# A change to a kernel

A Trainium2 kernel in raw Bass. Each change is traced through the code before it is run; then its result is given, and at the end why.

## The inputs

From the reference program:

~~~python
D_MODEL = 1024
BATCH = 1
SEQ = 256
DEPTH = 1
N_HEADS = 8
HEAD_DIM = 64
ATTN_WIDTH = N_HEADS * HEAD_DIM
KV_RANK = 128
IDX_HEADS = 8
IDX_DIM = 64
TOPK_MAX = 256
Q_BLOCK = 128
CHUNK = 128
GMLP_GROUPS = 4
GMLP_GROUP_DIM = 128
GMLP_WIDTH = GMLP_GROUPS * GMLP_GROUP_DIM
NUM_BUCKETS = 32
MAX_DISTANCE = 128
N_GROUPS = 4
EXPERTS_PER_GROUP = 8
N_EXPERTS = N_GROUPS * EXPERTS_PER_GROUP
TOP_K_INNER = 2
D_FF_EXPERT = 256
EPS = 1e-6
IN_SIZES = (ATTN_WIDTH, KV_RANK, IDX_HEADS * IDX_DIM, IDX_DIM, IDX_HEADS, GMLP_WIDTH, GMLP_WIDTH, D_MODEL, D_MODEL)
IN_COLS = ATTN_WIDTH + KV_RANK + IDX_HEADS * IDX_DIM + IDX_DIM + IDX_HEADS + 2 * GMLP_WIDTH + 2 * D_MODEL
DEPTH_2 = 2
D_RG = D_MODEL
RG_HEADS = 8
RG_HEAD_DIM = D_RG // RG_HEADS
D_ML = D_MODEL
ML_HEADS = 4
ML_HEAD_DIM = D_ML // ML_HEADS
D_MIX = D_RG + D_ML
D_IN = 2 * D_RG + 3 * D_ML
CONV_WIDTH = 4
RG_C = 8.0
ML_CHUNK = 128
_drawn_inputs = setup_inputs
def setup_inputs(seed=0):
    out = dict(first_inputs(seed))
    for name, value in second_inputs(seed + 1).items():
        if name != "x":
            out[name + "_2"] = value
    return out
def setup_inputs(seed=0):
    import zlib
    import numpy as np
    out = dict(_drawn_inputs(seed))
    spreads = {}
    factors = {'kv_norm_g': 4.859,
     'ln_v_g': 8.0,
     'ln_v_b': 8.0,
     'b_spatial': 8.0,
     'norm2_g': 3.461,
     'router_group_b': 3.947,
     'router_expert_b': 3.647,
     'final_norm_g': 5.505,
     'norm_g_2': 8.0,
     'rg_conv_b_2': 6.334,
     'rg_w_a_2': 3.06,
     'rg_b_a_2': 8.0,
     'rg_b_x_2': 8.0,
     'ml_conv_b_2': 8.0,
     'ml_w_if_2': 8.0,
     'ml_norm_g_2': 8.0,
     'final_g_2': 2.854}
    for name, (base, spread) in spreads.items():
        noise = np.random.default_rng([zlib.crc32(name.encode()), seed]).standard_normal(out[name].shape)
        drawn = base * np.exp(spread * noise) if base else spread * noise
        out[name] = __import__('jax').numpy.asarray(drawn.astype(out[name].dtype))
    for name, factor in factors.items():
        out[name] = (out[name] * factor).astype(out[name].dtype)
    return out
~~~

## The kernel

This version passes the check below. Parts that the changes do not touch are left out, as marked.

~~~python
from contextlib import ExitStack
import numpy as np
import concourse.bass as bass
from concourse import mybir
F32 = mybir.dt.float32
ALU = mybir.AluOpType
ACT = mybir.ActivationFunctionType
AX = mybir.AxisListType
P = 128
T = 256
TT = T // P
D = 1024
KB = D // P
# ... lines 14 to 19 left out
EXPERTS = EG * EPG
FF = 256
EPS = 1e-6
LAYERS = 2
MLH, MLD = 4, 256
# ... lines 25 to 27 left out
VW = MLD + 1
CW = 256
RING = 6
# ... lines 31 to 35 left out
for kind in SEQUENCE:
    G = 4 if kind in "QL" else 2
    first = {"Q": 0, "S": FIXED_LIGHT, "H": FIXED, "L": FIXED + HEAVY}[kind] + G * len([k for k, _, _ in UNITS if k == kind])
    UNITS.append((kind, len(LOAD_RANKS), G))
    LOAD_RANKS += range(first, first + G)
NU = len(UNITS)
assert sorted(LOAD_RANKS) == list(range(EXPERTS))
# ... lines 43 to 48 left out
MASKED, TAKEN = -1e38, -3e38
SCALE = HD ** -0.5
# ... lines 51 to 57 stand in the diff
ADA_FIRST, ADA_POOL = 2, 6
EARLY_LOADS = (14, 18, 22, 41, 42, 43, 44, 45, 48)
def pieces_of_first():
    left = [("ada", l, j) for l in range(LAYERS) for j in range(3 * D // CW)]
# ... lines 62 to 67 left out
    for j in range(4):
        tags.append(("out", j))
        for _ in range((1, 1, 2, 0)[j]):
            tags.append(left.pop(0))
    assert not left
    return tags
def pieces_of_layer(l):
    tags = [("in2", l, j * CW) for j in range(4)] + [("rg", l)]
    tags += [("in2", l, c + j * CW) for c in (D, 2 * D) for j in range(4)]
    tags += [("in2", l, 3 * D + j * CW) for j in range(2)]
    tags += [("ml", l, n) for n in ("ml_w_q_2", "ml_w_k_2", "ml_w_v_2")]
    tags += [("in2", l, 3 * D + j * CW) for j in range(2, 4)]
    tags += [("in2", l, 4 * D + j * CW) for j in range(4)]
    tags += [("out2", l, kh, j) for kh, j in OUT_ORDER]
    return tags
LOG1P = [1.0 / k for k in (17, 15, 13, 11, 9, 7, 5, 3)]
class Banks:
    def __init__(self, banks, done, free):
        self.banks, self.done, self.free = banks, done, free
        self.put, self.got, self.names = 0, 0, {}
    def acquire(self, pe, name=None):
        n = self.put
        self.put += 1
        self.names[name] = n + 1
        if n >= len(self.banks):
            pe.wait_ge(self.free, n + 1 - len(self.banks))
        return self.banks[n % len(self.banks)]
    def take(self, eng):
        n = self.got
        self.got += 1
        eng.wait_ge(self.done, n + 1)
        return self.banks[n % len(self.banks)]
    def upto(self, name):
# ... lines 101 to 106 stand in the diff
    def skip(self, sem, n):
        self.count[sem.name] = self.count.get(sem.name, 0) + n
    def __call__(self, ins, sem=None):
        sem = sem or self.sem
        n = self.count.get(sem.name, 0) + 1
        self.count[sem.name] = n
        ins.then_inc(sem, 1)
        self.eng.wait_ge(sem, n)
def build(nc, a, out):
    with ExitStack() as ctx:
        def sb(name, shape):
            return ctx.enter_context(nc.sbuf_tensor(name, shape, F32))
        def sem(name):
            return ctx.enter_context(nc.semaphore(name))
        psum = [ctx.enter_context(nc.psum_tensor(f"bank{i}", [P, 512], F32)) for i in range(8)]
        ring = [sb(f"ring{i}", [P, KB * CW]) for i in range(RING)]
        x = sb("x", [P, TT, D])
        hT = sb("hT", [P, KB, T])
        tmp = sb("tmp", [P, 2048])
        rxp = sb("rxp", [P, KB * XW])
        mxp = sb("mxp", [P, KB * XW])
        s0, s1, s2, s3, s4 = (sb(f"s{i}", [P, MLH * 2 * VW]) for i in range(5))
        z0, z1, s5, s6, s7 = (sb(n, [P, 2048]) for n in ("z0", "z1", "s5", "s6", "s7"))
        vaug_t = sb("vaug", [P, TT * MLH * VW])
        w4 = sb("w4", [P, 1024])
        gateB = sb("gateB", [P, D])
        oth_t = sb("oth", [P, 2048])
        ident = sb("ident", [P, P])
# ... lines 135 to 141 left out
        colM = sb("colM", [P, LAYERS, 16])
        small = sb("small", [P, 64])
# ... lines 144 to 149 left out
        rdiag = sb("rdiag", [P, TT, P])
# ... lines 151 to 163 left out
        squares = s6[:, :].rearrange("p (t d) -> p t d", t=TT)
# ... lines 165 to 205 left out
        hgT = z0[:, 0:KB * P].rearrange("p (b s) -> p b s", b=KB)
        he = z0[:, 1024:1024 + FF]
        heTs = z0[:, 1024 + FF:1024 + 2 * FF].rearrange("p (b s) -> p b s", b=2)
        thgs = z0[:, 1024 + 2 * FF:1024 + 3 * FF]
        sg = z0[:, 1024 + 3 * FF:2048]
        ye = z1[:, 0:D]
# ... lines 212 to 214 left out
        part_sq = small[:, 48:48 + 4 * TT]
        hTd = tmp[:, :].rearrange("p (b t) -> p b t", b=KB)
# ... lines 217 to 226 left out
        upto = mxp[:, 352:352 + P]
# ... lines 228 to 230 left out
        gfin = gateB
# ... lines 232 to 235 left out
        rxc, thr, thi, aa, tl = v8(s0), v8(s1), v8(s2), v8(s3), v8(s4)
        zr, zm = v8(z0), v8(z1)
        mc, mqT, mkT = v8(s5), v8(s6), v8(s7)
# ... lines 239 to 248 stand in the diff
        bd = s4[0:MLH, 0:4 * T].rearrange("p (c h t) -> p c h t", c=TT, h=MLH)
        stb0 = tmp[:, 256:256 + 2 * T].rearrange("p (b t) -> p b t", b=2)
        stb1 = tmp[:, 1032:1032 + 2 * P].rearrange("p (b t) -> p b t", b=2)
        vaug = vaug_t[:, :].rearrange("p (t h c) -> p t h c", t=TT, h=MLH)
        oth = oth_t[:, :].rearrange("p (t c) -> p t c", t=TT)
        hh = s3[:, 0:2048].rearrange("p (t c) -> p t c", t=TT)
        ymT = v8(s4)
        gatescr = nc.dram_tensor("gate_scratch", (LAYERS, KB, P), F32)
        gatescr_ap = gatescr.ap() if hasattr(gatescr, "ap") else gatescr
        def bcast(ap, n):
            return bass.AP(ap.tensor, ap.offset, [[0, P], [1, n]])
# ... lines 260 to 265 stand in the diff
        S = {n: sem(n) for n in (
            "x_loaded", "xT_first", "xT_second", "sq_a", "sq_v", "hT_ready", "rows_loaded", "small_loaded", "attn_loaded", "c_loaded", "ada_scaled", "epsc_ready", "rel_loaded", "const_ready", "rowsL_loaded",
            "ssq_ready", "root_wanted", "root_ready", "xn_ready", "bias_loaded",
# ... lines 269 to 273 left out
            "row_wanted", "row_ready", "hq_ready",
            "sp_wanted", "sp_ready", "csil_tanh", "ln_loaded",
            "norm2_loaded", "routed", "most_ready", "slots_ready", "gather_done", "gather_ready", "combT_done",
            "combT_ready", "ye_ready", "mixed", "heT_done", "heT_ready", "down_half",
# ... lines 278 to 284 stand in the diff
        NB1 = len(first)
# ... lines 286 to 291 stand in the diff
        moe_slots = [RING + i for i in (7, 8, 6, 0, 2, 3, 1, 4, 5)] + [(NB1 + i) % RING for i in range(RING)] + \
            [RING + i for i in (9, 10, 11)]
        NM = len(moe_slots)
        N_PIECES = NB1 + 3 * EXPERTS + len(tail)
        slot = [n % RING for n in range(NB1)] + [moe_slots[m % NM] for m in range(3 * EXPERTS)] + \
            [(NB1 + t) % RING for t in range(len(tail))]
        fill_value, filled = [], [0] * len(slots_of)
        for n in range(N_PIECES):
            filled[slot[n]] += 16
            fill_value.append(filled[slot[n]])
        expert_chunk, expert_order = {}, []
        for _, j0, G in UNITS:
            for c in range(3):
                for j in range(j0, j0 + G):
                    expert_chunk[j, c] = E0 + len(expert_order)
                    expert_order.append((j, c))
        def ada_done(n):
            if ADA_FIRST <= n < ADA_FIRST + ADA_POOL:
                return S["ada_summed"], n + 1 - ADA_FIRST
            return S["ada_summed_v"], n + 1 - (ADA_POOL if n >= ADA_FIRST else 0)
        chunk_free = []
        @block.tensor
        def _(pe):
            state = {"n": 0, "free": 0, "ada": 0}
            def chunk(k=None):
                n = state["n"]
                state["n"] += 1
                pe.wait_ge(slot_full[slot[n]], fill_value[n])
                return slots_of[slot[n]]
            def tr(dst, src, k=P):
                return pe.transpose(dst, src, ident[0:k, 0:k])
            def projT(w, m, rhs, pool, name=None, nk=KB, k0=0, tag=None):
                b = pool.acquire(pe, name)
# ... lines 325 to 331 left out
            def used(pool=A, mm=None):
                if mm is None:
                    chunk_free.append((pool.done, pool.put))
                else:
                    state["free"] += 1
                    mm.then_inc(chunk_used, 1)
                    chunk_free.append((chunk_used, state["free"]))
# ... lines 339 to 343 left out
            pe.wait_ge(S["ident_ready"], 1)
# ... lines 345 to 439 left out
            for h in range(HEADS + 1):
# ... lines 441 to 450 left out
                if h >= 1:
# ... lines 452 to 458 left out
                    tr(b[:, 2 * P:3 * P], pn[1][:, P:2 * P]).then_inc(A.done, 1)
# ... lines 460 to 487 left out
            def turn_x(pool, j, tiles):
                pe.wait_ge(C.free, C.upto(f"xo{j}{tiles[-1]}"))
# ... lines 490 to 539 left out
            def loaded(j, c):
                n = expert_chunk[j, c]
                pe.wait_ge(slot_full[slot[n]], fill_value[n])
# ... lines 543 to 642 left out
            pe.wait_ge(A.free, A.put)
# ... lines 644 to 660 left out
            with pe.Else():
# ... lines 662 to 675 left out
                tr(psum[2][:, 0:P], ident[:, :]).then_inc(S["mixed"], 4 * NU - 4)
# ... lines 677 to 683 left out
            for l in range(LAYERS):
# ... lines 685 to 688 left out
                for tt in range(TT):
                    pe.wait_ge(S["diag_ready"], TT * l + tt + 1)
# ... lines 691 to 785 left out
                def z_job():
# ... lines 787 to 790 left out
                    if m % 2:
                        used()
# ... lines 793 to 795 left out
                b = B.acquire(pe, f"cols{l}")
                for n, (r, o) in enumerate(((2, 0), (2, P), (3, 0), (3, P))):
                    mm = tr(b[:, n * MLH:(n + 1) * MLH], rows[:, r, o:o + P], MLH)
                mm.then_inc(B.done, 1)
                def spread(c):
                    pe.wait_ge(S["bd_ready"], TT * l + c + 1)
                    b = B.acquire(pe, f"E{l}{c}")
# ... lines 803 to 805 left out
                def scores(h):
                    b = B.acquire(pe, f"St{l}{h}")
# ... lines 808 to 814 left out
                for h in range(MLH):
# ... lines 816 to 820 left out
                    b = B.acquire(pe, f"nm{l}0{h}")
                    pe.matmul(b[:, 0:VW], stb0[:, h % 2, 0:P], vaug[:, 0, h, :], start=True, stop=True).then_inc(B.done, 1)
                    b = B.acquire(pe, f"nm{l}1{h}")
                    pe.matmul(b[:, 0:VW], stb0[:, h % 2, P:T], vaug[:, 0, h, :], start=True, stop=False)
# ... lines 825 to 855 stand in the diff
            for hf in range(2):
# ... lines 857 to 859 left out
            def load(n, src):
                i = slot[n]
                if i in last_on:
                    sp.wait_ge(*chunk_free[last_on[i]])
                last_on[i] = n
                sp.dma_start(slots_of[i][:, :], src).then_inc(slot_full[i], 16)
            def expert_part(e, c):
                return a[("w_gate", "w_up", "w_down")[c]][0, e].rearrange("(p k) c -> p (k c)", p=P)
            overlaid = {RING: ((B.done, B.upto("S71")),), RING + 1: ((A.done, A.upto("o7")),),
# ... lines 869 to 871 left out
                        RING + 11: ((S["ada_summed"], ADA_POOL), (S["ada_summed_v"], ADA_CHUNKS - ADA_POOL),
                                    (B.free, B.upto("gm3")))}
            ids, early = {}, []
            def load_expert(n):
                j, c = expert_order[n]
                if n < NM:
                    for sem_value in overlaid.get(slot[E0 + n], ()):
                        sp.wait_ge(*sem_value)
                load(E0 + n, expert_part(ids.get(j, j), c))
            for n in range(NB1):
# ... lines 882 to 884 left out
                if n in EARLY_LOADS:
                    load_expert(len(early))
                    early.append(n)
# ... lines 888 to 897 left out
            sp.wait_ge(S["out_ready"], 1)
            sp.dma_start(out[0, 0:P, :], xf[:, 0, :]).then_inc(S["x_stored"], 16)
            sp.wait_ge(S["out_ready"], 2)
            sp.dma_start(out[0, P:T, 0:512], xf[:, 1, 0:512]).then_inc(S["x_stored"], 16)
            sp.wait_ge(S["x_stored"], 48)
        @block.scalar
        def _(act):
# ... lines 905 to 907 left out
            def roots(view):
                roots_n["n"] += 1
                act.wait_ge(S["root_wanted"], roots_n["n"])
                step(f(view, view, ACT.Sqrt), S["root_ready"])
# ... lines 912 to 929 left out
            act.dma_start(csb, bcast(a["c_2"][0], D)).then_inc(S["c_loaded"], 16)
# ... lines 931 to 990 left out
            for h in range(HEADS + 1):
                gate_job()
                if h < HEADS:
                    for tt in range(TT):
# ... lines 995 to 999 left out
                        step(f(prob[h % 2][tt][:, 0:ns], sc[:, tt, 0:ns], ACT.Exp, bias=rt[:, tt:tt + 1],
                               accum_out=rt[:, 2 + tt:3 + tt]), S["p_ready"])
# ... lines 1002 to 1012 left out
            def part_squares(j, tt):
                act.wait_ge(C.free, C.upto(f"xo{j}{tt}"))
                step(f(squares_r, x[:, tt, j * CW:(j + 1) * CW], ACT.Square,
                       accum_out=part_sq[:, 4 * tt + j:4 * tt + j + 1]), S["ssq_ready"])
# ... lines 1017 to 1035 left out
            def gathered(u):
# ... lines 1037 to 1041 left out
                f(combT[:, u % 2, :], psum[2][:, 0:T], ACT.Copy).then_inc(S["combT_ready"], 1)
            def unit(u):
                _, j0, G = UNITS[u]
                act.wait_ge(S["gu_done"], j0 + G)
                f(thgs, psum[3][:, 0:FF], ACT.Tanh, scale=0.5).then_inc(S["tanh_gate"], 1)
                act.wait_ge(S["heT_done"], u + 1)
                f(heTs, psum[3][:, 0:2 * P].rearrange("p (b s) -> p b s", b=2), ACT.Copy).then_inc(S["heT_ready"], 1)
                if u + 1 < NU:
                    gathered(u + 1)
                for hf in range(2):
# ... lines 1052 to 1055 left out
                    f(ye[:, hf * 512:(hf + 1) * 512], psum[5 + hf][:, :], ACT.Copy).then_inc(S["ye_ready"], 1)
            def gate_tanh(e):
# ... lines 1058 to 1060 left out
                f(thg[:, e % 2, :], psum[e % 2][:, :], ACT.Tanh, scale=0.5).then_inc(S["tanh_gate"], 1)
# ... lines 1062 to 1071 left out
            for n, (tt, lo, hi) in enumerate(((0, 0, D), (1, 0, 512), (1, 512, D))):
                act.wait_ge(S["xg_out"], n + 2)
# ... lines 1074 to 1087 stand in the diff
                    act.wait_ge(S["turn_done"], 4 * l + kb // 2 + 1)
                    c = (kb % 2) * T
                    step(f(hT[:, kb, :], psum[4 + kb // 2][:, c:c + T], ACT.Identity, scale=gs[:, kb:kb + 1],
                           bias=adac[:, l, kb:kb + 1]), S["turned_a"])
                if l == 0:
                    roots(small[:, 6:8])
# ... lines 1094 to 1097 left out
                act.dma_start(gateB[:, :], bcast(gatescr_ap[l].rearrange("k p -> (k p)"), D)).then_inc(S["gate_loaded"], 16)
                for h in range(KB):
                    b = A.take(act)
                    if h == 0:
                        act.wait_ge(S["mod_ready"], l + 1)
                    step(f(thr[:, h, :], b[:, 0:T], ACT.Tanh, scale=0.5, bias=hb[:, l, h:h + 1]))
                    step(f(thi[:, h, :], b[:, T:2 * T], ACT.Tanh, scale=0.5, bias=hb[:, l, KB + h:KB + h + 1]), A.free)
                for h in range(KB):
                    step(f(aa[:, h, :], thr[:, h, :], ACT.Exp, scale=n4[:, 1, h:h + 1], bias=n4[:, 1, h:h + 1]))
                    step(f(tl[:, h, :], thr[:, h, :], ACT.Tanh, scale=n4[:, 0, h:h + 1], bias=n4[:, 0, h:h + 1]),
                         S["rg_gate"])
                def silu_part(dst, th_dst, name):
                    for m in range(KB):
                        b = A.take(act)
                        step(f(dst[:, m, :], b[:, 0:T], ACT.Copy))
# ... lines 1113 to 1136 left out
                for tt in range(TT):
                    for hp in range(2):
                        b = A.take(act)
                        step(f(vaug[:, tt, 2 * hp:2 * hp + 2, 0:MLD], b[:, :].rearrange("p (h c) -> p h c", h=2),
                               ACT.Copy), A.free)
                act.wait_ge(S["rg_done"], l + 1)
                for h in range(MLH):
                    b = A.take(act)
                    step(f(mvT[:, 2 * h:2 * h + 2, :], b[:, :].rearrange("p (m t) -> p m t", m=2), ACT.Copy), A.free)
# ... lines 1146 to 1152 left out
                def z_job():
                    m = z_left.pop(0)
                    b = A.take(act)
                    step(f(zm[:, m, :], b[:, 0:T], ACT.Copy))
                    if m >= 2:
                        act.wait_ge(S["zm_ready"], l * KB + m - 1)
# ... lines 1159 to 1166 left out
                    step(f(decay0[:, h, :], decay0[:, h, :], ACT.Exp, bias=cols[:, 2, h:h + 1]), S["exps_ready"])
                    step(f(eh, eh, ACT.Exp, bias=cols[:, 3, h:h + 1]), S["exps_ready"])
                while z_left:
                    z_job()
                act.wait_ge(S["zm_ready"], (l + 1) * KB)
                step.skip(A.free, 8)
                A.got += 8
                for h in range(MLH):
                    for c in range(TT):
                        act.wait_ge(B.free, B.upto(f"nm{l}{c}{h}"))
                        step(f(mth[:, 0, :], hh[:, c, h * MLD:(h + 1) * MLD], ACT.Square,
                               accum_out=small[:, 16 + c * MLH + h:17 + c * MLH + h]), S["ssq_ready"])
                roots(small[:, 24:32])
                layer_squares(l)
            act.wait_ge(S["root_out"], TT * LAYERS)
            act.wait_ge(S["xf_ready"], 8)
            step(f(xf[:, 1, 512:D], xf[:, 1, 512:D], ACT.Copy, scale=small[:, 3:4]), S["out_ready_a"])
            act.dma_start(out[0, P:T, 512:D], xf[:, 1, 512:D]).then_inc(S["x_stored"], 16)
        @block.vector
        def _(v):
            step = Chain(v, s_dve)
            tsc, stt, tten = v.tensor_scalar, v.scalar_tensor_tensor, v.tensor_tensor
            roots_n = {"n": 0, "ssq": 0}
            def rstd(dst, src, scale, signal=None):
                roots_n["n"] += 1
                step(tsc(dst, src, scale, EPS, ALU.mult, ALU.add), S["root_wanted"])
                v.wait_ge(S["root_ready"], roots_n["n"])
                step(v.reciprocal(dst, dst), signal)
            def log1p(dst, e, y, t):
                step(tsc(t, e, 2.0, None, ALU.add))
# ... lines 1197 to 1199 left out
                step(tsc(dst, t, LOG1P[0], None, ALU.mult))
# ... lines 1201 to 1203 left out
                step(tsc(dst, dst, 2.0, None, ALU.mult))
# ... lines 1205 to 1216 left out
            def ada_sums(count):
                for n in range(ada["n"], ada["n"] + count):
                    c = ada_chunks[n]
                    v.wait_ge(slot_full[c % RING], fill_value[c])
# ... lines 1221 to 1223 left out
                    step(stt(w[:, D:2 * D], w[:, D:2 * D], 0.5, csb, ALU.mult, ALU.mult,
                             accum_out=adac[:, l, 2 * j + 1:2 * j + 2]), S["ada_summed_v"])
# ... lines 1226 to 1330 left out
            v.wait_ge(S["ssq_ready"], roots_n["ssq"])
# ... lines 1332 to 1429 left out
            def modulation(l):
                mod = adac[:, l, :]
                if l == 0:
                    v.wait_ge(S["ada_summed"], ADA_POOL)
# ... lines 1434 to 1442 left out
            def act_own(u):
                v.wait_ge(S["tanh_gate"], u + 1)
                stt(sg, thgs, 1.0, psum[3][:, 0:FF], ALU.add, ALU.mult).then_inc(S["silu_ready"], 1)
# ... lines 1446 to 1449 left out
            def mix_add(u):
                for r in range(4):
# ... lines 1452 to 1455 left out
                    tten(xs, psum[MIX_BANKS[r]][:, :], xs, ALU.add).then_inc(S["down_out"], 2)
            def gu(e, par):
                v.wait_ge(S["tanh_gate"], e + 1)
                stt(sga, thg[:, par, :], 1.0, psum[par][:, :], ALU.add, ALU.mult).then_inc(S["silu_ready"], 1)
# ... lines 1460 to 1513 left out
            v.wait_ge(S["ssq_ready"], roots_n["ssq"])
# ... lines 1515 to 1521 left out
            def tile_rstd(tt):
                v.wait_ge(S["ssq_ready"], roots_n["ssq"] + 7 + tt)
                step(v.tensor_reduce(small[:, 2 + tt:3 + tt], part_sq[:, 4 * tt:4 * tt + 4], AX.X, ALU.add))
                rstd(small[:, 2 + tt:3 + tt], small[:, 2 + tt:3 + tt], 1.0 / D, S["root_out"])
            for l in range(LAYERS):
# ... lines 1527 to 1574 left out
                step(tsc(rows[:, 2, :], rows[:, 1, :], -1.0, None, ALU.mult))
# ... lines 1576 to 1578 left out
                step(stt(rows[:, 1, :], rows[:, 1, :], 0.0, rows[:, 4, :], ALU.min, ALU.subtract))
                step(v.tensor_tensor_scan(rows[:, 7, :], onesr[:, 0:1].broadcast_to([MLH, T]), rows[:, 1, :], 0.0, ALU.mult,
                                          ALU.add))
                step(tten(rows[:, 3, :], rows[:, 0, :], rows[:, 7, :], ALU.subtract))
                step(v.tensor_tensor_scan(rows[:, 4, :], rows[:, 3, :], rows[:, 3, :], 0.0, ALU.max, ALU.max))
                step(tsc(rows[:, 5, :], rows[:, 4, :], -1.0, None, ALU.mult))
# ... lines 1585 to 1590 left out
                step(tsc(oth_t[:, :], oth_t[:, :], 1.0, None, ALU.add))
                z_left = list(range(KB))
                def z_job():
                    m = z_left.pop(0)
                    v.wait_ge(A.free, A.upto(f"mz{l}{m}"))
                    step(stt(zm[:, m, :], zth[m % 2], 1.0, zm[:, m, :], ALU.add, ALU.mult), S["zm_ready"])
                b = B.take(v)
                step(v.tensor_copy(cols[:, :, :], b[:, 0:16].rearrange("p (n h) -> p n h", n=4)), B.free)
                late = later[:, :].unsqueeze(1).broadcast_to([P, MLH, P])
                b = B.take(v)
                step(tten(decay0[:, :, 0:P], b[:, :].rearrange("p (h t) -> p h t", h=MLH), late, ALU.add), B.free)
                b = B.take(v)
                step(v.tensor_copy(decay0[:, :, P:T], b[:, :].rearrange("p (h t) -> p h t", h=MLH)))
                step(tten(decay1, b[:, :].rearrange("p (b i t) -> p b i t", b=2, i=2),
# ... lines 1605 to 1610 stand in the diff
                    step(stt(stb0[:, h % 2, :], b[:, 0:T], MLD ** -0.5, decay0[:, h, :], ALU.mult, ALU.mult))
                    step(stt(stb1[:, h % 2, :], b[:, T:T + P], MLD ** -0.5, decay1[:, h // 2, h % 2, :], ALU.mult, ALU.mult),
                         B.free)
                weigh(0)
                for h in range(MLH):
                    if h + 1 < MLH:
                        weigh(h + 1)
                    for c in range(TT):
                        b = B.take(v)
                        step(tsc(rt[:, 0:1], b[:, MLD:VW], -1.0, None, ALU.mult))
                        step(stt(rt[:, 0:1], rt[:, 0:1], cols[:, c, h:h + 1], b[:, MLD:VW], ALU.max, ALU.max))
                        step(v.reciprocal(rt[:, 1:2], rt[:, 0:1]))
                        step(stt(hh[:, c, h * MLD:(h + 1) * MLD], b[:, 0:MLD], rt[:, 1:2],
# ... lines 1624 to 1629 stand in the diff
                step(tsc(small[:, 24:32], small[:, 24:32], 0.25, None, ALU.mult))
                for c in range(TT):
                    for h in range(MLH):
                        hv = hh[:, c, h * MLD:(h + 1) * MLD]
# ... lines 1634 to 1663 stand in the diff
            step = Chain(g, s_pool)
            step(g.memset(epsc[:, :], EPS), S["epsc_ready"])
            step(g.memset(allone[:, :], 1.0), S["ident_ready"])
            step(g.memset(ident[:, :], 0.0))
            step(g.affine_select(out=ident[:, :], in_=ident[:, :], compare_op=ALU.not_equal, fill=1.0, base=0,
# ... lines 1669 to 1672 left out
            g.wait_ge(slot_full[slot[0]], fill_value[0])
# ... lines 1674 to 1679 left out
            g.dma_start(colL[:, :, :], a["col_layers"].rearrange("p (l n) -> p l n", l=LAYERS)) \
                .then_inc(S["rowsL_loaded"], 16)
            g.dma_start(colM[:, :, :], a["col_ml"].rearrange("p (l n) -> p l n", l=LAYERS)) \
                .then_inc(S["rowsL_loaded"], 16)
            g.dma_start(bias, a["bias_by_distance"].rearrange("p (h j) -> p h j", h=HEADS)).then_inc(S["rel_loaded"], 16)
            g.dma_start(wsT, a["spatial_T"].rearrange("j (g i) -> j g i", g=GROUPS)).then_inc(S["ws_loaded"], 16)
# ... lines 1686 to 1689 left out
            g.dma_start(norm2, bcast(a["norm2_g"][0], D)).then_inc(S["norm2_loaded"], 16)
            g.dma_start(wif[:, :, :, :], a["if_cols"].rearrange("p (l k g) -> p l k g", l=LAYERS, k=24)) \
                .then_inc(S["gate_b_loaded"], 16)
            g.dma_start(bif[:, :, :], a["if_b"].rearrange("h (l k) -> h l k", l=LAYERS)).then_inc(S["gate_b_loaded"], 16)
# ... lines 1694 to 1721 left out
            def ada_sums(count):
                for n in range(ADA_FIRST + ada["n"], ADA_FIRST + ada["n"] + count):
                    c = ada_chunks[n]
                    g.wait_ge(slot_full[c % RING], fill_value[c])
                    w = ring[c % RING][:, :].rearrange("p (i d) -> p i d", i=2)
                    step(g.tensor_tensor(w, w, csb.unsqueeze(1).broadcast_to([P, 2, D]), ALU.mult), S["ada_scaled"])
# ... lines 1728 to 1732 left out
            g.wait_ge(S["ws_loaded"], 16)
# ... lines 1734 to 1737 left out
            g.dma_start(gfin[:, :], bcast(a["final_norm_g"], D)).then_inc(S["gfin_loaded"], 16)
            g.wait_ge(S["norm2_loaded"], 16)
            for j in range(4):
                ms = slice(j * (P // 4), (j + 1) * (P // 4))
                for tt in range(TT):
                    g.wait_ge(C.free, C.upto(f"xo{j}{tt}"))
# ... lines 1744 to 1748 left out
            for r in range(4):
                cs = slice((r % 2) * 512, (r % 2 + 1) * 512)
                g.wait_ge(S["moe_out"], r + 1)
                step(g.tensor_tensor(xn[:, r // 2, cs], x[:, r // 2, cs], gfin[:, cs], ALU.mult), S["xg_out"])
            step(g.memset(rxv[:, :, 0:PAD], 0.0))
            step(g.memset(mxv[:, :, 0:PAD], 0.0))
            step(g.memset(vaug[:, :, :, MLD:VW], 1.0), S["pads_ready"])
# ... lines 1756 to 1766 stand in the diff
    nf = np.maximum(n, 1).astype(np.float32)
    large = exact + (np.log(nf / np.float32(exact)) / np.float32(np.log(128 / exact))
# ... lines 1769 to 1772 left out
def piece(w, tag):
# ... lines 1774 to 1776 left out
    elif kind == "latent":
        t = np.concatenate([by_column(w["w_in"][0], c, n) for c, n in
                            ((C_KI, 64), (C_CKV, RANK), (C_WI, 8), (C_KI, 56))], axis=2)
    elif kind == "ada":
        l, j = at
        t = w["w_ada_2"][l][:, j * CW:(j + 1) * CW].T.reshape(2, P, D).transpose(1, 0, 2)
    elif kind == "proj":
        t = np.concatenate([by_column(w[n][0], at[0] * CW) for n in ("w_proj_a", "w_proj_b")], axis=1)
    elif kind == "out":
        t = by_column(w["w_out"][0], at[0] * CW)
    elif kind == "in2":
        t = by_column(w["w_in_2"][at[0]], at[1])
    elif kind == "rg":
        t = np.concatenate([w[n][at[0]].transpose(1, 0, 2) for n in ("rg_w_a_2", "rg_w_x_2")], axis=2)
    elif kind == "ml":
        t = by_column(w[at[1]][at[0]].reshape(-1, MLD))
    else:
        l, kh, j = at
        t = by_column(w["w_out_2"][l][kh * D:(kh + 1) * D], j * CW)
# ... lines 1796 to 1830 left out
~~~

## The check

Each version is built for the chip and then run in the instruction-level simulator with its race detector on. The run must end, and the outputs must be finite and agree with the reference within bounds. A version can fail by a data race, a semaphore race, a deadlock, NaN or inf, wrong values, a read of memory that it has not written, or a refusal by the build. The simulator fills memory that was never written with NaN and refuses most reads of bytes that still belong to an earlier tile.

## Change 1, to the kernel above

~~~diff
--- before.py
+++ after.py
@@ -51,7 +51,10 @@
 IDX_SCALE = (8 ** -0.5) * (64 ** -0.5)
 C_Q, C_CKV, C_QI, C_KI, C_WI, C_U, C_V, C_GA, C_GB = 0, 512, 640, 1152, 1216, 1224, 1736, 2248, 3272
 V_NORM, V_ADA, V_RCW, V_MCW, V_RCB, V_BA, V_BX, V_LAM = 0, 8, 32, 64, 96, 104, 112, 120
-OUT_ORDER = ((0, 0), (0, 1), (1, 0), (1, 1), (0, 2), (1, 2), (0, 3), (1, 3))
+OUT_ORDER = ((0, 0), (0, 1), (1, 0), (1, 1), (0, 2), (0, 3), (1, 2), (1, 3))
+PRODUCTS = (("A11", "B11"), ("A12", "B21"), ("S2", "T2"), ("S3", "T3"), ("S1", "T1"), ("A22", "T4"), ("S4", "B22"))
+Y_BANKS = (7, 4)
+X_ORDER = ((1, 0), (0, 1), (0, 0), (1, 1), (1, 2), (0, 3), (0, 2), (1, 3))
 MIX_BANKS = (7, 4, 0, 1)
 ADA_CHUNKS = LAYERS * 3 * D // CW
 ADA_LAG = 1
@@ -101,6 +104,13 @@
         return self.names[name]
     def bank(self, n):
         return self.banks[(n - 1) % len(self.banks)]
+def of_weights(wa, wb, extra):
+    t3, t2, t4 = extra
+    return {"B11": wa[:, 0:4, :], "B21": wa[:, 4:8, :], "B12": wb[:, 0:4, :], "T1": wb[:, 0:4, :], "B22": wb[:, 4:8, :],
+            "T3": t3, "T2": t2, "T4": t4}
+def of_rows(yT, sums):
+    return {"A11": yT[:, 0:4, P:T], "A12": yT[:, 4:8, P:T], "A21": yT[:, 0:4, 0:P], "A22": yT[:, 4:8, 0:P],
+            "S1": sums[:, 0], "S2": sums[:, 1], "S3": sums[:, 2], "S4": sums[:, 3]}
 class Chain:
     def __init__(self, eng, sem):
         self.eng, self.sem, self.count = eng, sem, {}
@@ -239,10 +249,14 @@
         mth = v8(tmp)
         mvT = v8(s3)
         rows = s2[0:MLH, 0:8 * T].rearrange("p (r t) -> p r t", r=8)
-        gfin2 = s0[:, 0:D]
+        gfin2 = s5[:, 0:D]
+        quarter = lambda s: s.rearrange("p (k c) -> p k c", k=4)
+        extra_of = [[quarter(s) for s in (z0[:, 0:1024], z0[:, 1024:2048], s5[:, 1024:2048])],
+                    [quarter(s) for s in (s0[:, 0:1024], s0[:, 1024:2048], w4[:, :])]]
+        row_sums_of = [s[:, 0:2048].rearrange("p (i k t) -> p i k t", i=4, k=4) for s in (s2, s7)]
+        parts = [tmp[:, 256 + CW * i:256 + CW * (i + 1)] for i in range(5)]
         xf = s3[:, 0:2048].rearrange("p (t d) -> p t d", t=TT)
         stats, moments, ms1 = rt[:, 80:104], rt[:, 104:108], rt[:, 108:110]
-        gated = tmp[:, 256:768].rearrange("p (t c) -> p t c", t=TT)
         zth = (tmp[:, 0:T], tmp[:, 1546:1546 + T])
         decay0 = mxv[:, 0:MLH, PAD:PAD + T]
         decay1 = mxv[:, MLH:MLH + 2, PAD:PAD + T].rearrange("p b (i t) -> p b i t", i=2)
@@ -260,6 +274,7 @@
         A = Banks([psum[(i + A_TURN) % 4] for i in range(4)], sem("a_done"), sem("a_free"))
         B = Banks(psum[4:8], sem("b_done"), sem("b_free"))
         C = Banks(psum[4:6], sem("c_done"), sem("c_free"))
+        Y = Banks([psum[i] for i in Y_BANKS], sem("y_done"), sem("y_free"))
         slot_full = [sem(f"slot_full{i}") for i in range(RING + 12)]
         chunk_used = sem("chunk_used")
         s_act, s_dve, s_pool = sem("act_step"), sem("dve_step"), sem("pool_step")
@@ -278,7 +293,7 @@
             "rg_done", "place_ready", "kcT_done", "kcT_ready", "kcp_done",
             "kcp_ready", "ckv_ready", "xT_ready", "router_done", "rstd_ready", "xg_raw", "xg_scaled",
             "xgT_done", "xgT_ready", "moe_out", "xg_out", "x_normed", "x_part", "turn_done", "turned_a", "turned_v", "xf_ready",
-            "out_ready", "out_ready_a", "root_out", "diag_ready", "ada_summed", "ada_summed_v", "zm_ready", "ident_ready", "ws_loaded")}
+            "out_ready", "out_ready_a", "root_out", "sums_ready", "row_sums_ready", "product_done", "first_copied", "diag_ready", "ada_summed", "ada_summed_v", "zm_ready", "ident_ready", "ws_loaded")}
         full = lambda t: t[:, :].rearrange("p (k c) -> p k c", k=KB)
         first = pieces_of_first()
         ada_chunks = [n for n, tag in enumerate(first) if tag[0] == "ada"]
@@ -286,6 +301,9 @@
         tail = [tag for l in range(LAYERS) for tag in pieces_of_layer(l)]
         E0 = NB1
         L0 = NB1 + 3 * EXPERTS
+        chunk_of = {tag: L0 + i for i, tag in enumerate(tail)}
+        def product_at(p, i):
+            return psum[((0, Y_BANKS[0], 1, 2, 3, 5, 6), (Y_BANKS[1], 0, Y_BANKS[0], 5, 1, 2, 3))[p][i]][:, 0:CW]
         block = ctx.enter_context(nc.Block())
         slots_of = ring + [t[:, 0:KB * CW] for t in (s0, s1, s2, s3, s4, s5, vaug_t, s6, s7, oth_t)] + \
             [hT[:, :, :].rearrange("p b t -> p (b t)"), rxp[:, 0:KB * CW]]
@@ -825,31 +843,63 @@
                     pe.matmul(b[:, 0:VW], stb1[:, h % 2, :], vaug[:, 1, h, :], start=False, stop=True).then_inc(B.done, 1)
                 pe.wait_ge(S["rg_done"], l + 1)
                 assert not z_left
-                xo = {}
-                for n, (kh, j) in enumerate(OUT_ORDER):
-                    if n == 2:
-                        pe.wait_ge(S["hq_ready"], l + 1)
-                        for m in range(KB):
-                            b = B.acquire(pe, f"ym{l}{m}")
-                            for tt in range(TT):
-                                mm = tr(b[:, tt * P:(tt + 1) * P], hh[:, tt, m * P:(m + 1) * P])
-                            mm.then_inc(B.done, 1)
-                    w = full(chunk())
-                    yT = ymT if kh else thr
-                    for tt in range(TT):
-                        if kh == 0:
-                            xo[j, tt] = A.acquire(pe, f"xo{l}{j}{tt}")
-                        for kb in range(KB):
-                            if (n, tt) == (2, 0):
-                                pe.wait_ge(B.free, B.upto(f"ym{l}{kb}"))
-                            mm = pe.matmul(xo[j, tt][:, 0:CW], yT[:, kb, tt * P:(tt + 1) * P], w[:, kb, :],
-                                           start=(kh == 0 and kb == 0), stop=(kh == 1 and kb == KB - 1))
+                pe.wait_ge(A.free, A.put)
+                assert B.bank(B.put) is psum[Y_BANKS[1]] and B.bank(B.put - 1) is psum[Y_BANKS[0]]
+                def product(p, kh, i, ys, ws):
+                    r, w = PRODUCTS[i]
+                    for kb in range(4):
+                        if (p, kh) == (0, 1) and i < 2:
+                            pe.wait_ge(Y.free, Y.upto(f"ym{l}{(4 * i + kb) // 2}"))
+                        mm = pe.matmul(product_at(p, i), ys[r][:, kb, :], ws[w][:, kb, :],
+                                       start=(kh == 0 and kb == 0), stop=(kh == 1 and kb == 3))
+                    return mm
+                for p in range(2):
+                    for kh in range(2):
+                        if (p, kh) == (0, 1):
+                            pe.wait_ge(S["hq_ready"], l + 1)
+                            pe.wait_ge(B.free, B.put)
+                            for n in range(KB // 2):
+                                b = Y.acquire(pe, f"ym{l}{n}")
+                                for i in range(2):
+                                    for tt in range(TT):
+                                        mm = tr(b[:, i * T + tt * P:i * T + (tt + 1) * P],
+                                                hh[:, tt, (2 * n + i) * P:(2 * n + i + 1) * P])
+                                mm.then_inc(Y.done, 1)
+                        pair = 4 * l + 2 * p + kh
+                        ws = of_weights(full(chunk()), full(chunk()), extra_of[kh])
+                        ys = of_rows((thr, ymT)[kh], row_sums_of[kh])
+                        if (p, kh) == (0, 0):
+                            late_product = (ys, ws)
+                        for i in range(7):
+                            if (p, kh, i) == (0, 0, 1):
+                                continue
+                            if (p, kh, i) == (0, 1, 1):
+                                pe.wait_ge(Y.free, Y.upto(f"ym{l}2"))
+                                product(0, 0, 1, *late_product).then_inc(chunk_used, 1)
+                            if i in (2, 5):
+                                pe.wait_ge(S["sums_ready"], 4 * pair + (3 if i == 2 else 4))
+                            if i in (2, 3, 6):
+                                pe.wait_ge(S["row_sums_ready"], 8 * l + 4 * kh + (2 if i == 2 else 3 if i == 3 else 4))
+                            if (p, kh, i) == (0, 0, 5):
+                                pe.wait_ge(B.free, B.put - 2)
+                            if (p, kh) == (1, 0) and i == 1:
+                                pe.wait_ge(S["first_copied"], 2 * l + 1)
+                            if (p, kh) == (1, 0) and i in (2, 3):
+                                pe.wait_ge(S["x_part"], 8 * l + (1 if i == 2 else 4))
+                            mm = product(p, kh, i, ys, ws)
+                            if kh == 1:
+                                mm.then_inc(S["product_done"], 1)
                         if kh == 1:
-                            mm.then_inc(A.done, 1)
-                    if kh == 0:
-                        used(mm=mm)
-                    else:
-                        chunk_free.append((A.done, A.upto(f"xo{l}{j}1")))
+                            chunk_free.append((S["product_done"], 14 * l + 7 * p + 7))
+                            chunk_free.append((S["product_done"], 14 * l + 7 * p + 7))
+                        elif p == 1:
+                            used(mm=mm)
+                            chunk_free.append(chunk_free[-1])
+                        else:
+                            mm.then_inc(chunk_used, 1)
+                            chunk_free.append((chunk_used, state["free"] + 2))
+                            chunk_free.append((chunk_used, state["free"] + 1))
+                            state["free"] += 2
             assert state["n"] == N_PIECES, state
         @block.sync
         def _(sp):
@@ -1074,14 +1124,18 @@
                 step(f(squares[:, tt, lo:hi], xn[:, tt, lo:hi], ACT.Square, accum_out=small[:, 8 + n:9 + n]),
                      S["ssq_ready"])
             roots(small[:, 2:4])
+            def first_copy(l, p):
+                act.wait_ge(S["product_done"], 14 * l + 7 * p + 1)
+                step(f(parts[0], product_at(p, 0), ACT.Copy), S["first_copied"])
             def layer_squares(l):
-                for j in range(4):
-                    for tt in range(TT):
-                        act.wait_ge(S["x_part"], l * 8 + 2 * j + tt + 1)
-                        step(f(squares[:, tt, j * CW:(j + 1) * CW], x[:, tt, j * CW:(j + 1) * CW], ACT.Square,
-                               accum_out=part_sq[:, 4 * tt + j:4 * tt + j + 1]), S["ssq_ready"])
-                        if j == 3:
-                            roots(small[:, 2 + tt:3 + tt])
+                for n, (tt, j) in enumerate(X_ORDER):
+                    if n % 4 == 0:
+                        first_copy(l, n // 4)
+                    act.wait_ge(S["x_part"], l * 8 + n + 1)
+                    step(f(squares[:, tt, j * CW:(j + 1) * CW], x[:, tt, j * CW:(j + 1) * CW], ACT.Square,
+                           accum_out=part_sq[:, 4 * tt + j:4 * tt + j + 1]), S["ssq_ready"])
+                    if n >= 6:
+                        roots(small[:, 2 + tt:3 + tt])
             for l in range(LAYERS):
                 act.wait_ge(S["mod_ready"], l + 1)
                 for kb in (0, 1, 4, 5):
@@ -1605,6 +1659,23 @@
                           later[:, :].unsqueeze(1).unsqueeze(1).broadcast_to([P, 2, 2, P]), ALU.add), B.free)
                 z_job()
                 z_job()
+                def weight_sums(p, kh):
+                    na, nb = (chunk_of["out2", l, kh, 2 * p + i] for i in range(2))
+                    for n in (na, nb):
+                        v.wait_ge(slot_full[slot[n]], fill_value[n])
+                    if p == 1:
+                        v.wait_ge(*chunk_free[chunk_of["out2", l, kh, 1]])
+                    w = of_weights(full(slots_of[slot[na]]), full(slots_of[slot[nb]]), extra_of[kh])
+                    step(tten(w["T3"], w["B22"], w["B12"], ALU.subtract), S["sums_ready"])
+                    step(tten(w["T1"], w["B12"], w["B11"], ALU.subtract), S["sums_ready"])
+                    step(tten(w["T2"], w["B22"], w["T1"], ALU.subtract), S["sums_ready"])
+                    step(tten(w["T4"], w["B21"], w["T2"], ALU.subtract), S["sums_ready"])
+                def row_sums(kh):
+                    y = of_rows((thr, ymT)[kh], row_sums_of[kh])
+                    step(tten(y["S1"], y["A21"], y["A22"], ALU.add), S["row_sums_ready"])
+                    step(tten(y["S2"], y["S1"], y["A11"], ALU.subtract), S["row_sums_ready"])
+                    step(tten(y["S3"], y["A11"], y["A21"], ALU.subtract), S["row_sums_ready"])
+                    step(tten(y["S4"], y["A12"], y["S2"], ALU.subtract), S["row_sums_ready"])
                 def weigh(h):
                     b = B.take(v)
                     v.wait_ge(S["exps_ready"], l * 8 + 2 * h + 2)
@@ -1624,6 +1695,10 @@
                                  oth[:, c, h * MLD:(h + 1) * MLD], ALU.mult, ALU.mult), B.free)
                     for _ in range(Z_BETWEEN[h]):
                         z_job()
+                    if h == 0:
+                        weight_sums(0, 0)
+                    if h == 1:
+                        row_sums(0)
                 roots_n["ssq"] += 8
                 v.wait_ge(S["ssq_ready"], roots_n["ssq"])
                 rstd(small[:, 24:32], small[:, 16:24], 0.25 / MLD)
@@ -1634,30 +1709,53 @@
                         n = 24 + c * MLH + h
                         ins = tsc(hv, hv, small[:, n:n + 1], None, ALU.mult)
                         step(ins, S["hq_ready"]) if (c, h) == (1, MLH - 1) else step(ins)
+                weight_sums(0, 1)
                 for m in range(KB):
-                    b = B.take(v)
-                    step(stt(ymT[:, m, :], b[:, 0:T], colM[:, l, 8 + m:9 + m], zm[:, m, :], ALU.mult, ALU.mult), B.free)
+                    i = m % 2
+                    if i == 0:
+                        b = Y.take(v)
+                    step(stt(ymT[:, m, :], b[:, i * T:(i + 1) * T], colM[:, l, 8 + m:9 + m], zm[:, m, :], ALU.mult, ALU.mult),
+                         Y.free if i else None)
+                row_sums(1)
+                weight_sums(1, 0)
                 if l + 1 < LAYERS:
                     modulation(l + 1)
                 v.wait_ge(S["gate_loaded"], 16 * (l + 1))
-                for j in range(4):
-                    for tt in range(TT):
-                        n = A.upto(f"xo{l}{j}{tt}")
-                        v.wait_ge(A.done, n)
-                        cs = slice(j * CW, (j + 1) * CW)
-                        tten(gated[:, tt, :], A.bank(n)[:, 0:CW], gateB[:, cs], ALU.mult).then_inc(A.free, 1)
-                        v.wait_ge(A.free, n)
-                        step(tten(x[:, tt, cs], x[:, tt, cs], gated[:, tt, :], ALU.add), S["x_part"])
-                        if j == 3:
-                            tile_rstd(tt)
-                            if l + 1 < LAYERS:
-                                step(tsc(rdiag[:, tt, :], ident[:, :], small[:, 2 + tt:3 + tt], None, ALU.mult),
-                                     S["diag_ready"])
-                            else:
-                                v.wait_ge(S["xf_ready"], 7 + tt)
-                                w = (D, 512)[tt]
-                                step(tsc(xf[:, tt, 0:w], xf[:, tt, 0:w], small[:, 2 + tt:3 + tt], None, ALU.mult),
-                                     S["out_ready"])
+                def add_to_x(n, c):
+                    tt, j = X_ORDER[n]
+                    cs = slice(j * CW, (j + 1) * CW)
+                    step(tten(c, c, gateB[:, cs], ALU.mult))
+                    step(tten(x[:, tt, cs], x[:, tt, cs], c, ALU.add), S["x_part"])
+                    if n >= 6:
+                        tile_rstd(tt)
+                        if l + 1 < LAYERS:
+                            step(tsc(rdiag[:, tt, :], ident[:, :], small[:, 2 + tt:3 + tt], None, ALU.mult),
+                                 S["diag_ready"])
+                        else:
+                            v.wait_ge(S["xf_ready"], 7 + tt)
+                            w = (D, 512)[tt]
+                            step(tsc(xf[:, tt, 0:w], xf[:, tt, 0:w], small[:, 2 + tt:3 + tt], None, ALU.mult),
+                                 S["out_ready"])
+                def combine(p):
+                    p1, top, low, last, c11 = parts
+                    def product(i):
+                        v.wait_ge(S["product_done"], 14 * l + 7 * p + i + 1)
+                        return product_at(p, i)
+                    v.wait_ge(S["first_copied"], 2 * l + p + 1)
+                    step(tten(c11, product(1), p1, ALU.add))
+                    add_to_x(4 * p, c11)
+                    step(tten(top, product(2), p1, ALU.add))
+                    step(tten(low, product(3), top, ALU.add))
+                    step(tten(top, product(4), top, ALU.add))
+                    step(tten(last, product(4), low, ALU.add))
+                    add_to_x(4 * p + 1, last)
+                    step(tten(low, product(5), low, ALU.add))
+                    add_to_x(4 * p + 2, low)
+                    step(tten(top, product(6), top, ALU.add))
+                    add_to_x(4 * p + 3, top)
+                combine(0)
+                weight_sums(1, 1)
+                combine(1)
                 roots_n["ssq"] += 8
         @block.gpsimd
         def _(g):
@@ -1756,11 +1854,10 @@
             g.wait_ge(S["hq_ready"], LAYERS)
             g.dma_start(gfin2, bcast(a["final_g_2"], D)).then_inc(S["gfin_loaded"], 16)
             g.wait_ge(S["gfin_loaded"], 32)
-            for j in range(4):
+            for n, (tt, j) in enumerate(X_ORDER):
                 cs = slice(j * CW, (j + 1) * CW)
-                for tt in range(TT):
-                    g.wait_ge(S["x_part"], 8 * LAYERS - 8 + 2 * j + tt + 1)
-                    step(g.tensor_tensor(xf[:, tt, cs], x[:, tt, cs], gfin2[:, cs], ALU.mult), S["xf_ready"])
+                g.wait_ge(S["x_part"], 8 * LAYERS - 8 + n + 1)
+                step(g.tensor_tensor(xf[:, tt, cs], x[:, tt, cs], gfin2[:, cs], ALU.mult), S["xf_ready"])
 def bucket_of_distance():
     n = np.maximum(T - 1 - np.arange(512), 0)
     exact = BUCKETS // 2
~~~

### Trace

**Step 1. Hunks in order.**
- Constants: `OUT_ORDER` is reordered; `PRODUCTS`, `Y_BANKS = (7, 4)` and `X_ORDER` are new.
- `of_weights` and `of_rows` name quarter views of two weight chunks, `thr`/`ymT` and sum buffers.
- Views: `gfin2` moves to s5; `extra_of` uses z0, s5, s0, w4; `row_sums_of` uses s2, s7; `parts` uses tmp 256..1535; `gated` goes.
- - A fourth rotation `Y` covers banks 7 and 4 with `y_done` and `y_free`.
- Semaphores `sums_ready`, `row_sums_ready`, `product_done`, `first_copied` are added; also `chunk_of` and `product_at`.
- TensorE: the `xo` acquisitions from A and the eight `ym` acquisitions from B go; 7 products per half p replace them.
- ScalarE: `first_copy` is added, and `layer_squares` follows `X_ORDER`.
- VectorE: `weight_sums`, `row_sums`, `combine`; the `A.free` increments of the old output loop go.
- GpSimd: the last multiply follows `X_ORDER`.

**Step 2. Is the algebra right?** S1=A21+A22, S2=S1-A11, S3=A11-A21, S4=A12-S2; T3=B22-B12, T1=B12-B11 (in place over B12, after T3 has read it), T2=B22-T1, T4=B21-T2. With P1=A11·B11, `c11` is P1+A12·B21. `top`=P1+S2T2; `low`=top+S3T3; `top`+=S1T1; `last`=low+S1T1=C22; `low`+A22T4=C21, since this T4 has its sign turned; `top`+S4B22=C12. A11 is tt=1, so C11, C22, C21, C12 are (1,2p), (0,2p+1), (0,2p), (1,2p+1). `X_ORDER` lists exactly (1,0),(0,1),(0,0),(1,1) and then (1,2),(0,3),(0,2),(1,3). The values agree.

**Step 3. Do the weight chunks match?** PE calls `chunk()` twice per (p, kh): (0,0),(0,1); (1,0),(1,1); (0,2),(0,3); (1,2),(1,3). The new order matches. For (p,kh)=(0,0) wa is still needed by the late product; its entry is `state["free"] + 2`, and wb's is `+ 1`. The last product of (0,0) gives +1 and the late product +2. `weight_sums(1, 0)` waits for chunk (0,1), the +1 value, before it rewrites the extras. That closes T2, T3 and T4 of kh=0, because the late product reads B21 in the chunk only.

**Step 4. `sums_ready` values.** Pair 0 needs 3 and then 4; `weight_sums(0,0)` gives 1..4. Pair 1 needs 7 and 8, from `weight_sums(0,1)`. Pair 3 needs 15 and 16, from `weight_sums(1,1)` after `combine(0)`. `combine(0)` waits on products of p=0 only, so there is no cycle there. Row sums in layer 0: kh=0 needs 2,3,4 and kh=1 needs 6,7,8, with eight increments per layer.

**Step 5. PSUM banks in p=0.** Products take 0,7,1,2,3,5,6. Banks 0-3 are covered by `pe.wait_ge(A.free, A.put)`. Under the assert, the last B bank is 4 and the one before is 7, so 6 is B.put-2; `pe.wait_ge(B.free, B.put - 2)` covers 5 and 6. Bank 7 waits for the late product, after `Y.upto(f"ym{l}2")`, the last Y use of bank 7. Whether the assert itself holds depends partly on left-out acquisitions; the change removes eight per layer, which does not alter B's residue modulo 4.

**Step 6. Banks in p=1.** The list is 4,0,7,5,1,2,3. Bank 4 follows the wait for ym3 in product 1 of kh=1. Bank 0 waits for `first_copied` 2l+1. Bank 7 waits for `x_part` 8l+1, which comes after the read of product 1. Bank 5 waits for 8l+4, after every read of p=0. Banks 1, 2 and 3 follow on the same in-order queue. Each accumulation owns a bank, so no `first_mm` clears another group's bits; this is the zero-region rule of the Trainium skill's PSUM page.

**Step 7. Who counted the removed A acquisitions?** The old TensorE loop acquired `xo{l}{j}{tt}` from A, four j times two tt, eight per layer, with eight `A.done` increments. VectorE gave eight `A.free` increments through `then_inc(A.free, 1)`. ScalarE steps over these eight with:
`step.skip(A.free, 8)` and `A.got += 8`
after the z jobs. The diff touches ScalarE only in the `first_copy`/`layer_squares` hunk, so both lines remain. The new products signal `product_done`, never `A.done`, and no new VectorE line increments `A.free`.

**Step 8. Could those eight stand for some other A banks?** Take G as what ScalarE had taken or skipped at the end of the z jobs. In the old code PE's put then went to G+8 before layer 1's own acquisitions. Any further A use consumed elsewhere in layer 1 had to be covered by further, unchanged skips. The old program's totals had to agree: `Chain.__call__` waits for exactly its own count of `A.free`, and `take` waits for exactly n+1 of `A.done`. Removing eight puts and no skip therefore leaves ScalarE eight high, whatever the hidden lines contain.

**Step 9. Run into layer 1.** Layer 0 finishes: no ScalarE take of A follows the skip there, and the bumped count only lives in Python. In layer 1, PE acquires the gate banks in the order of `for h in range(KB)`. ScalarE's `b = A.take(act)` at h=0 waits for `A.done` ≥ n+9, where PE's matching bank gives n+1. The bank index is unchanged since 8 mod 4 is 0, but the threshold is not. PE can run at most four banks ahead of `A.free`: `pe.wait_ge(self.free, n + 1 - len(self.banks))`. It gives at most n+4 and then waits for frees which must come from ScalarE. ScalarE needs n+9, so neither moves.

**Step 10. Even past that take, would the free count agree?** `step(..., A.free)` sets its target from `count`, also raised by eight through `skip`. After its own increment ScalarE would wait for a value eight above the real one. A second place, then, where ScalarE stops for good.

**Step 11. Remaining places.** `gfin2` in s5[:, 0:D] does not meet `extra_of[0]`'s s5[:, 1024:2048]. `parts` ends at 1536, below the zth view at 1546. `Y.take` runs for m even and frees for m odd: four takes, four frees per layer. GpSimd's `x_part` thresholds 8+n+1 match `X_ORDER`. Diagonal order is n=6 (tt 0), n=7 (tt 1), matching PE's wait; at n=6 the only unread product is bank 3, outside the turn banks 4-7.

**Step 12. Forecast.** The algebra, the bank plan and the new counters hold. The stale `A.got += 8` and `step.skip(A.free, 8)` should leave ScalarE waiting in layer 1 for completions that TensorE cannot produce, on every schedule. The assert on B's rotation is a smaller open risk. A deadlock is expected first.

Verdict before the run: it deadlocks (chance of passing: 5 in 100).

### Result

The version deadlocked.

~~~text
DeadlockException: Deadlock detected!
simulate(): machine quiescent with 45 timeline(s) still parked — deadlock:
  core 0 I-10170: parked on SemWait { wait: SyncWait { sync_type: semaphore, id: 187, ant_name: Some("hq_ready"), wait_mode: sem_ge_imm, wait_value: Some(2), wait_reg: None }, receive_overhead_ns: 8 }
  core 0 I-4326: parked on SemWait { wait: SyncWait { sync_type: semaphore, id: 101, ant_name: Some("a_free"), wait_mode: sem_ge_imm, wait_value: Some(142), wait_reg: None }, receive_overhead_ns: 29 }
  core 0 I-5776: parked on SemWait { wait: SyncWait { sync_type: semaphore, id: 100, ant_name: Some("a_done"), wait_mode: sem_ge_imm, wait_value: Some(147), wait_reg: None }, receive_overhead_ns: 0 }
[cut]
~~~

## Trying a fix

Steps 7 to 9 found this fault. The `a_done` wait for 147 is a `chunk_free` wait of the sync engine's `load`; ScalarE's stale take is not among the printed waits. The `a_free` wait for 142 is likely TensorE's, on banks 139 to 142; `hq_ready` 2 is GpSimd's. The message is cut.

~~~diff
--- before.py
+++ after.py
@@ -1224,6 +1224,4 @@
                     z_job()
                 act.wait_ge(S["zm_ready"], (l + 1) * KB)
-                step.skip(A.free, 8)
-                A.got += 8
                 for h in range(MLH):
                     for c in range(TT):
~~~

Without the two lines ScalarE's `A.done` and `A.free` targets count only banks that TensorE still acquires, so layer 1 should take its gate banks and run to the end. Nothing is allocated. The risk is a second fault hidden so far: layer 1 had not run, and the reuse of s2, s5, s7, w4 and of banks 0 to 3 across the layer edge rests partly on left-out lines. The printed waits look sufficient. Chance of passing: 80 in 100.

The patched version passed the check.

The run confirms that the two stale lines were the only fault this check meets; the patched version was not run on a chip. The patch cures the fault and gives up nothing of the change. The fix's "layer 1 had not run" is too strong: the stop falls inside layer 1. "on banks 139 to 142" guesses at a left-out line: in `acquire`, that wait would mean bank 146. No printed place needs the same mending.

## Why change 1 failed

The rule that decides is in the code of `Banks` and `Chain`: a count raised by hand at build time has to stand for acquisitions and increments that other engines still make. In the kernel before the change, the eight `xo` banks per layer and VectorE's `then_inc(A.free, 1)` matched the skip. A chip would hang as well, since the Trainium skill's page on debugging hangs names unsatisfiable semaphore waits as a cause (not run).

The trace in hindsight. Steps 7 to 9 decided it: eight removed acquisitions against a skip left in place, then the unreachable threshold. Step 9's "at most n+4" rests on `acquire`; the printed lines do not settle which call issued TensorE's likely wait, nor how many frees had come by then. Step 8 reasoned over left-out A uses, and the passing run supports it. Step 10's raised free count went with the same repair. The assert on B's rotation, left open in step 5, held, since the build completed. The patched version keeps the algebra, banks and new counters of steps 2 to 6 and passed.

To carry over. When a change takes acquisitions out of a bank rotation whose consumers keep their counts at build time, find every other engine's hand-written `skip` or `got +=` that stood for them, and recount the next layer's first take.
